# A change to a kernel

A Trainium2 kernel in Tile. Each change is traced through the code before it is run; then its result is given, and at the end why.

## The inputs

From the reference program:

~~~python
D_MODEL = 1024
BATCH = 1
SEQ = 2048
DEPTH = 1
DEC_BATCH = 1
DEC_SEQ = 1024
PAST_LEN = 128
CONV_WIDTH = 512
CONV_KERNEL = 31
N_HEADS = 4
HEAD_DIM = 64
V_DIM = 2 * HEAD_DIM
ATTN_WIDTH = N_HEADS * V_DIM
QK_WIDTH = N_HEADS * 2 * HEAD_DIM
ROPE_THETA = 10000.0
Q_BLOCK = 128
ALPHA = (2.0 * DEPTH) ** 0.25
BETA = (8.0 * DEPTH) ** -0.25
LN_EPS = 1e-5
SPLIT_SIZES = (CONV_WIDTH, CONV_WIDTH, CONV_WIDTH,
               QK_WIDTH, QK_WIDTH, ATTN_WIDTH,
               ATTN_WIDTH,
               D_MODEL, D_MODEL)
IN_WIDTH = sum(SPLIT_SIZES)
SPLIT_POINTS = tuple(int(v) for v in np.cumsum(SPLIT_SIZES)[:-1])
kernel_name = "hybrid_conformer_diffattn_encoder"
_first_inputs = setup_inputs
_narrow_inputs = setup_inputs
~~~

The reference program's inputs, by name, type and shape:

~~~text
x_prompt: float32 [1, 2048, 1024]
x_sample: float32 [1, 1024, 1024]
w_in: float32 [1, 1024, 5632]
b_in: float32 [1, 5632]
conv_dw: float32 [1, 31, 512]
conv_dw_b: float32 [1, 512]
conv_ln_g: float32 [1, 512]
conv_ln_b: float32 [1, 512]
w_conv_proj: float32 [1, 512, 1024]
b_conv_proj: float32 [1, 1024]
lam_q1: float32 [1, 64]
lam_k1: float32 [1, 64]
lam_q2: float32 [1, 64]
lam_k2: float32 [1, 64]
subln_g: float32 [1, 128]
w_attn_o: float32 [1, 512, 1024]
w_out: float32 [1, 1024, 1024]
b_out: float32 [1, 1024]
ln_g: float32 [1, 1024]
ln_b: float32 [1, 1024]
~~~

## The kernel

This version passes the check below.

~~~python
import math
from contextlib import ExitStack
import numpy as np
import concourse.bass as bass
import concourse.tile as tile
from concourse import mybir
from concourse._compat import with_exitstack
F32 = mybir.dt.float32
F32R = mybir.dt.float32r
AF = mybir.ActivationFunctionType
ALU = mybir.AluOpType
PSUM = bass.MemoryType.PSUM
DRAM = bass.MemoryType.DRAM
P = 128
DM = 1024
KT = DM // P
CW = 512
CT = CW // P
TAPS = 31
HALO = (TAPS - 1) // 2
NH = 4
HD = 64
TB = 1024
LENS = (2048, 1024)
LAM_INIT = 0.8 - 0.6 * math.exp(-0.3 * 0)
ALPHA = 2.0 ** 0.25
EPS = 1e-5
SCALE = 1.0 / math.sqrt(HD)
KAPPA = 2.0 ** -11
LAG = 13
ROOT_MAX = 1.8446742e19
GLU_A, GLU_B, CGATE, Q, K, V, AGATE, MCONV, MATTN = 0, 2, 4, 6, 8, 10, 12, 14, 18
@with_exitstack
def encoder_kernel(ctx: ExitStack, tc: tile.TileContext, t: dict):
    nc = tc.nc
    const = ctx.enter_context(tc.tile_pool(name="const", bufs=1))
    dram = ctx.enter_context(tc.tile_pool(name="dram", bufs=1, space=DRAM))
    def cload(name, shape, src=None):
        s = const.tile(shape, F32, name=name)
        nc.sync.dma_start(s, t[name] if src is None else src)
        return s
    bin_sb = cload("b_in_cols", [P, 44])
    dw_sb = cload("conv_dw", [P, CT, TAPS])
    cvec = cload("conv_vecs", [P, 3, CT])
    bcp = cload("b_conv_proj", [P, KT])
    subg = cload("subln_g", [P, 1])
    ident = cload("ident", [P, P])
    lamv = cload("lam", [P, 4, HD], bass.AP(
        tensor=t["lam"].tensor, offset=t["lam"].offset, ap=[[0, P], [HD, 4], [1, HD]]))
    ones_c = const.tile([P, P], F32, name="ones_c")
    nc.vector.memset(ones_c, 1.0 / CW)
    ones1 = const.tile([P, P], F32, name="ones1")
    nc.vector.memset(ones1, 1.0)
    eps_t = const.tile([P, 1], F32, name="eps_t")
    nc.vector.memset(eps_t, EPS)
    zeros = const.tile([P, HALO], F32, name="zeros")
    nc.vector.memset(zeros, 0.0)
    lprod = const.tile([P, 2, HD], F32, name="lprod")
    nc.vector.tensor_mul(lprod, lamv[:, 0:4:2, :], lamv[:, 1:4:2, :])
    lsum = const.tile([P, 2], F32, name="lsum")
    nc.vector.reduce_sum(lsum, lprod, axis=mybir.AxisListType.X)
    nc.vector.tensor_scalar_min(lsum, lsum, 85.0)
    lexp = const.tile([P, 2], F32, name="lexp")
    nc.scalar.activation(lexp, lsum, AF.Exp)
    neglam = const.tile([P, 1], F32, name="neglam")
    nc.vector.tensor_sub(neglam, lexp[:, 1:2], lexp[:, 0:1])
    nc.vector.tensor_scalar_add(neglam, neglam, -LAM_INIT)
    nc.vector.tensor_scalar(neglam, neglam, 1e30, -1e30, op0=ALU.min, op1=ALU.max)
    lscale = const.tile([P, 1], F32, name="lscale")
    nc.vector.tensor_scalar(lscale, neglam, -1.0, 1.0, op0=ALU.mult, op1=ALU.max)
    nc.vector.tensor_max(lscale, lscale, neglam)
    nc.vector.reciprocal(lscale, lscale)
    kscale = const.tile([P, 1], F32, name="kscale")
    nc.vector.tensor_scalar_mul(kscale, lscale, KAPPA)
    thr = const.tile([P, 1], F32, name="thr")
    nc.vector.tensor_scalar_mul(thr, lscale, ROOT_MAX)
    nc.vector.tensor_mul(thr, thr, thr)
    epsl = const.tile([P, 1], F32, name="epsl")
    nc.vector.tensor_scalar_mul(epsl, lscale, math.sqrt(EPS))
    nc.vector.tensor_mul(epsl, epsl, epsl)
    nc.vector.tensor_scalar_max(epsl, epsl, 1e-35)
    gsub = const.tile([P, 1], F32, name="gsub")
    nc.vector.tensor_scalar_mul(gsub, subg, 1.0 - LAM_INIT)
    qd, kd, vd, sd, ud, cgd, agd, mcd, mad, ogd = ([] for _ in range(10))
    for g, L in enumerate(LENS):
        qd.append([dram.tile([2, P, L], F32, name=f"qd{g}_{h}") for h in range(NH)])
        kd.append([dram.tile([2, P, L], F32, name=f"kd{g}_{h}") for h in range(NH)])
        vd.append(dram.tile([2, L // P, P, CW], F32, name=f"vd{g}"))
        sd.append([dram.tile([P, L], F32, name=f"sd{g}_{i}") for i in range(CT)])
        ud.append([dram.tile([P, L + 2 * HALO], F32, name=f"ud{g}_{i}") for i in range(CT)])
        cgd.append([dram.tile([P, L], F32, name=f"cgd{g}_{i}") for i in range(CT)])
        agd.append([dram.tile([P, L], F32, name=f"agd{g}_{i}") for i in range(CT)])
        mcd.append([dram.tile([P, L], F32, name=f"mcd{g}_{i}") for i in range(KT)])
        mad.append([dram.tile([P, L], F32, name=f"mad{g}_{i}") for i in range(KT)])
        ogd.append([dram.tile([P, L], F32, name=f"ogd{g}_{i}") for i in range(NH)])
    def split(pool, tag, src, shape, bufs, lo_engine=None):
        hi = pool.tile(shape, F32R, name=tag + "h", bufs=bufs)
        lo = pool.tile(shape, F32R, name=tag + "l", bufs=bufs)
        nc.scalar.activation(hi, src, AF.Copy)
        (lo_engine or nc.vector).tensor_sub(lo, src, hi.bitcast(F32))
        return hi, lo
    def mm3(ps, a, b, first, last):
        (ah, al), (bh, bl) = a, b
        nc.tensor.matmul(ps, ah, bh, start=first, stop=False)
        nc.tensor.matmul(ps, al, bh, start=False, stop=False)
        nc.tensor.matmul(ps, ah, bl, start=False, stop=last)
    with ExitStack() as st:
        pool = lambda **k: st.enter_context(tc.tile_pool(reuse_waits="tile", **k))
        xp = pool(name="a_x", bufs=9)
        wp = pool(name="a_w", bufs=2)
        ev = pool(name="a_ev", bufs=2)
        psA = pool(name="a_ps", bufs=7, space=PSUM)
        psB = pool(name="a_ps2", bufs=1, space=PSUM)
        bv = ev.tile([P, CW], F32, name="bv", bufs=1)
        nc.sync.dma_start(bv, bass.AP(tensor=t["b_v"].tensor, offset=t["b_v"].offset, ap=[[0, P], [1, CW]]))
        def load_raw(src):
            raw = ev.tile([P, TB], F32, name="raw", bufs=4)
            nc.sync.dma_start(raw, src)
            return raw
        def load_w(c):
            hi = wp.tile([P, KT, 256], F32R, name="wh")
            lo = wp.tile([P, KT, 256], F32R, name="wl")
            for i in range(2):
                raw = load_raw(t["w_in"][c, :, 4 * i:4 * i + 4])
                ph, pl = hi[:, 4 * i:4 * i + 4], lo[:, 4 * i:4 * i + 4]
                raw = raw.rearrange("p (k f) -> p k f", f=256)
                nc.scalar.activation(ph, raw, AF.Copy)
                nc.gpsimd.tensor_sub(pl, raw, ph.bitcast(F32))
            return hi, lo
        def conv_chunk(g, n):
            t0 = n * 512
            acc = ev.tile([P, CT, 512], F32, name="acc", bufs=1)
            us = []
            for c in range(CT):
                u = ev.tile([P, 512 + 2 * HALO], F32, name="uc", bufs=3)
                nc.sync.dma_start(u, ud[g][c][:, t0:t0 + 512 + 2 * HALO])
                for k in range(TAPS):
                    src = u[:, k:k + 512]
                    if k == 0:
                        nc.vector.tensor_scalar(acc[:, c], src, dw_sb[:, c, 0:1], cvec[:, 0, c:c + 1],
                                                op0=ALU.mult, op1=ALU.add)
                    else:
                        nc.vector.scalar_tensor_tensor(acc[:, c], src, dw_sb[:, c, k:k + 1], acc[:, c],
                                                       op0=ALU.mult, op1=ALU.add)
                    yield
            sm = ev.tile([P, 512], F32, name="cvtmp", bufs=4)
            nc.gpsimd.tensor_add(sm, acc[:, 0], acc[:, 1])
            sm2 = ev.tile([P, 512], F32, name="cvtmp", bufs=4)
            nc.gpsimd.tensor_add(sm2, acc[:, 2], acc[:, 3])
            nc.gpsimd.tensor_add(sm, sm, sm2)
            yield
            mean = psB.tile([P, 512], F32, name="psB")
            nc.tensor.matmul(mean, ones_c, sm, start=True, stop=True)
            for c in range(CT):
                nc.vector.tensor_sub(acc[:, c], acc[:, c], mean)
                yield
            for c in range(CT):
                s = ev.tile([P, 512], F32, name="cvsq", bufs=2)
                nc.scalar.activation(s, acc[:, c], AF.Square)
                if c == 0:
                    q2 = s
                else:
                    nc.gpsimd.tensor_add(s, q2, s)
                    q2 = s
            yield
            var = psB.tile([P, 512], F32, name="psB")
            nc.tensor.matmul(var, ones_c, q2, start=True, stop=True)
            sd_ = ev.tile([P, 512], F32, name="cvtmp", bufs=4)
            nc.scalar.activation(sd_, var, AF.Sqrt, bias=eps_t)
            rs = ev.tile([P, 512], F32, name="cvtmp", bufs=4)
            nc.vector.reciprocal(rs, sd_)
            for _ in range(5):
                yield
            for c in range(CT):
                nc.vector.tensor_mul(acc[:, c], acc[:, c], rs)
                sg = ev.tile([P, 512], F32, name="cvsq", bufs=2)
                nc.scalar.activation(sg, acc[:, c], AF.Sigmoid, bias=cvec[:, 2, c:c + 1], scale=cvec[:, 1, c:c + 1])
                nc.vector.tensor_scalar(acc[:, c], acc[:, c], cvec[:, 1, c:c + 1], cvec[:, 2, c:c + 1],
                                        op0=ALU.mult, op1=ALU.add)
                nc.gpsimd.tensor_mul(acc[:, c], acc[:, c], sg)
                nc.sync.dma_start(sd[g][c][:, t0:t0 + 512], acc[:, c])
                yield
        convs = []
        def pump(n):
            while n and convs:
                if next(convs[0], "end") == "end":
                    convs.pop(0)
                else:
                    n -= 1
        order = []
        for i in range(2):
            order += [GLU_B + i, GLU_A + i]
        order += [K, K + 1, Q, Q + 1, V, V + 1, CGATE, CGATE + 1, AGATE, AGATE + 1]
        order += list(range(MCONV, MCONV + 4)) + list(range(MATTN, MATTN + 4))
        def etile(name="ev", shape=(P, 512), bufs=9, dt=F32):
            return ev.tile(list(shape), dt, name=name, bufs=bufs)
        def esplit(src):
            hi, lo = etile(dt=F32R), etile(dt=F32R)
            nc.scalar.activation(hi, src, AF.Copy)
            nc.vector.tensor_sub(lo, src, hi.bitcast(F32))
            return hi.bitcast(F32), lo.bitcast(F32)
        class Block:
            pass
        def evac(B, c, j, n, ps):
            g, f = B.g, 2 * c + j
            bias = bin_sb[:, f:f + 1]
            r0 = n * 512
            t0 = B.b * TB + r0
            if c in (GLU_B, GLU_B + 1):
                s = etile("glub", bufs=4)
                nc.scalar.activation(s, ps, AF.Sigmoid, bias=bias)
                B.glub[j, n] = s
            elif c in (GLU_A, GLU_A + 1):
                s = B.glub[j, n]
                nc.vector.scalar_tensor_tensor(s, ps, bias, s, op0=ALU.add, op1=ALU.mult)
                nc.sync.dma_start(ud[g][2 * (c - GLU_A) + j][:, HALO + t0:HALO + t0 + 512], s)
            elif c in (CGATE, CGATE + 1, AGATE, AGATE + 1):
                s, s2 = etile(), etile()
                nc.scalar.activation(s, ps, AF.Sigmoid, bias=bias)
                nc.vector.scalar_tensor_tensor(s2, ps, bias, s, op0=ALU.add, op1=ALU.mult)
                dst = cgd if c < AGATE else agd
                i = 2 * (c - (CGATE if c < AGATE else AGATE)) + j
                nc.sync.dma_start(dst[g][i][:, t0:t0 + 512], s2)
            elif c >= MCONV:
                s = etile()
                nc.scalar.activation(s, ps, AF.Sigmoid, bias=bias)
                dst, i = (mcd, 2 * (c - MCONV) + j) if c < MATTN else (mad, 2 * (c - MATTN) + j)
                nc.sync.dma_start(dst[g][i][:, t0:t0 + 512], s)
            else:
                h = 2 * (c - (Q if c < K else K)) + j
                q, sw = etile(), etile()
                nc.scalar.activation(q, ps, AF.Identity, bias=bias)
                for a in range(4):
                    d = a ^ 1
                    nc.sync.dma_start(sw[d * 32:(d + 1) * 32], q[a * 32:(a + 1) * 32])
                nc.gpsimd.tensor_mul(q, q, B.cos[:, r0:r0 + 512])
                nc.gpsimd.tensor_mul(sw, sw, B.sin[:, r0:r0 + 512])
                nc.gpsimd.tensor_add(q, q, sw)
                qh, ql = esplit(q)
                dst = qd if c < K else kd
                nc.sync.dma_start(dst[g][h][0, :, t0:t0 + 512], qh)
                nc.sync.dma_start(dst[g][h][1, :, t0:t0 + 512], ql)
        def evac_v(B, c, tt, ps):
            o = (c - V) * 256
            vt, vh, vl = (etile("v", (P, 256), 6, d) for d in (F32, F32R, F32R))
            nc.vector.tensor_add(vt, ps, bv[:, o:o + 256])
            nc.scalar.activation(vh, vt, AF.Copy)
            nc.vector.tensor_sub(vl, vt, vh.bitcast(F32))
            nc.sync.dma_start(vd[B.g][0, B.b * 8 + tt, :, o:o + 256], vh.bitcast(F32))
            nc.sync.dma_start(vd[B.g][1, B.b * 8 + tt, :, o:o + 256], vl.bitcast(F32))
        def load_x(bi, k, raw):
            hi = xp.tile([P, TB], F32R, name="xh")
            lo = xp.tile([P, TB], F32R, name="xl")
            nc.scalar.activation(hi, raw, AF.Copy)
            nc.vector.tensor_sub(lo, raw, hi.bitcast(F32))
            return hi, lo
        def start_block(bi):
            B = Block()
            B.bi, (B.g, B.b) = bi, blocks[bi]
            B.xs, B.glub = [], {}
            L = LENS[B.g]
            p0 = B.b * TB
            B.cos, B.sin = etile("cos", (P, TB), 1), etile("sin", (P, TB), 1)
            nc.sync.dma_start(B.cos, t["cos"][:, p0:p0 + TB])
            nc.sync.dma_start(B.sin, t["sin"][:, p0:p0 + TB])
            if B.b == 0:
                for c in range(CT):
                    nc.sync.dma_start(ud[B.g][c][:, 0:HALO], zeros)
                    nc.sync.dma_start(ud[B.g][c][:, HALO + L:], zeros)
            return B
        blocks = [(0, 0), (0, 1), (1, 0)]
        seq = [(bi, c) for bi in range(len(blocks)) for c in order]
        B = start_block(0)
        ws = [load_w(seq[0][1])]
        for k in range(KT):
            B.xs.append(load_x(0, k, load_raw(t["xT"][0, :, k, :])))
        for si, (bi, c) in enumerate(seq):
            w = ws.pop(0)
            last, first = c == order[-1], c == order[0]
            if si + 1 < len(seq):
                ws.append(load_w(seq[si + 1][1]))
            rate = 3 if bi == 0 else 5
            mm = lambda ps, j, n, k: mm3(ps, [wx[:, k, j * P:(j + 1) * P] for wx in w],
                                         [xx[:, n * 512:(n + 1) * 512] for xx in B.xs[k]], k == 0, k == KT - 1)
            jn = [(j, n) for j in range(2) for n in range(2)]
            if c in (V, V + 1):
                for tt in range(TB // P):
                    ps = psA.tile([P, 512], F32, name="psA")
                    for k in range(KT):
                        mm3(ps[:, :256], [xx[:, tt * P:(tt + 1) * P] for xx in B.xs[k]],
                            [wx[:, k] for wx in w], k == 0, k == KT - 1)
                    evac_v(B, c, tt, ps[:, :256])
                    pump(rate // 2)
            elif last or first:
                nxt = []
                raws = [load_raw(t["xT"][bi + 1, :, k, :]) for k in range(2)] if last and bi + 1 < len(blocks) else []
                pss = {x: psA.tile([P, 512], F32, name="psA") for x in jn}
                for k in range(KT):
                    for j, n in jn:
                        mm(pss[j, n], j, n, k)
                    if raws:
                        nxt.append(load_x(bi + 1, k, raws[k]))
                        if k + 2 < KT:
                            raws.append(load_raw(t["xT"][bi + 1, :, k + 2, :]))
                for j, n in jn:
                    evac(B, c, j, n, pss[j, n])
                pump(4 * rate)
                if nxt:
                    B = start_block(bi + 1)
                    B.xs = nxt
            else:
                for j, n in jn:
                    ps = psA.tile([P, 512], F32, name="psA")
                    for k in range(KT):
                        mm(ps, j, n, k)
                    evac(B, c, j, n, ps)
                    pump(rate)
            if c == GLU_A + 1:
                todo = [0, 1] if B.g else ([0] if B.b == 0 else [1, 2, 3])
                convs += [conv_chunk(B.g, n) for n in todo]
        pump(10 ** 6)
    with ExitStack() as st:
        kvp = st.enter_context(tc.tile_pool(name="b_kv", bufs=2))
        ep = st.enter_context(tc.tile_pool(name="b_e", bufs=7))
        ap_ = st.enter_context(tc.tile_pool(name="b_at", bufs=4))
        sm = st.enter_context(tc.tile_pool(name="b_sm", bufs=4))
        psS = st.enter_context(tc.tile_pool(name="b_s", bufs=2, space=PSUM))
        psT = st.enter_context(tc.tile_pool(name="b_t", bufs=2, space=PSUM))
        psO = st.enter_context(tc.tile_pool(name="b_o", bufs=1, space=PSUM))
        psM = st.enter_context(tc.tile_pool(name="b_m", bufs=1, space=PSUM))
        def load_kv(g, h):
            L = LENS[g]
            km, vv = [], []
            for c in range(2):
                kk = kvp.tile([P, 2048], F32R, name="km", bufs=4)
                for i in range(2):
                    nc.sync.dma_start(kk.bitcast(F32)[i * HD:(i + 1) * HD, :L], kd[g][h][i, c * HD:(c + 1) * HD, :])
                km.append(kk)
            for i in range(2):
                vx = kvp.tile([P, 16, P], F32R, name="vv", bufs=4)
                nc.sync.dma_start(vx.bitcast(F32)[:, :L // P, :],
                                  vd[g][i, :, :, h * P:(h + 1) * P].rearrange("t p e -> p t e"))
                vv.append(vx)
            return km, vv
        def load_q(g, h, q0):
            qt = []
            for c in range(2):
                for i in range(2):
                    qq = kvp.tile([P, 256], F32R, name=f"qq{c}{i}", bufs=2)
                    for r in range(2):
                        nc.sync.dma_start(qq.bitcast(F32)[r * HD:(r + 1) * HD, :],
                                          qd[g][h][i, c * HD:(c + 1) * HD, q0:q0 + 256])
                    qt.append(qq)
            return qt
        class Head:
            def __init__(self, g, h):
                self.g, self.h, self.L = g, h, LENS[g]
                self.km, self.vv = load_kv(g, h)
                self.osb = kvp.tile([P, 2048], F32, name="osb", bufs=2)
                self.stats = sm.tile([P, 2, 16], F32, name="stats", bufs=3)
        def scores(hd, pair):
            L, qp = hd.L, pair["qp"]
            qt = load_q(hd.g, hd.h, qp * 256)
            nh = L // 1024
            for j in range(2):
                es, ss = [], []
                for c in range(2):
                    e = ep.tile([P, 2048], F32, name="e")
                    mx = sm.tile([P, 2], F32, name="mx")
                    for hf in range(nh):
                        s = psS.tile([P, 1024], F32, name="s")
                        for n in range(2):
                            k0 = hf * 1024 + n * 512
                            for i in range(2):
                                nc.tensor.matmul(s[:, n * 512:(n + 1) * 512], qt[2 * c + i][:, j * P:(j + 1) * P],
                                                 hd.km[c][:, k0:k0 + 512], start=i == 0, stop=i == 1)
                        nc.vector.tensor_scalar(e[:, hf * 1024:(hf + 1) * 1024], s, -SCALE,
                                                mx[:, hf - 1:hf] if hf else None,
                                                op0=ALU.mult, op1=ALU.min, accum_out=mx[:, hf:hf + 1])
                        if hf == nh - 1:
                            sc = hd.stats[:, 1, qp * 2 + j:qp * 2 + j + 1] if c == 0 else sm.tile([P, 1], F32, name="ssum")
                            nc.scalar.activation(e[:, :L], e[:, :L], AF.Exp, bias=mx[:, nh - 1:nh], scale=-1.0,
                                                 accum_out=sc)
                            es.append(e)
                            ss.append(sc)
                            if c == 1:
                                cc = sm.tile([P, 1], F32, name="cc")
                                nc.vector.reciprocal(cc, ss[1])
                                nc.vector.scalar_tensor_tensor(cc, ss[0], neglam, cc, op0=ALU.mult, op1=ALU.mult)
                                nc.gpsimd.tensor_scalar(es[1][:, :L], es[1][:, :L], cc, 0.0, op0=ALU.mult, op1=ALU.add)
                                nc.gpsimd.tensor_add(es[0][:, :L], es[0][:, :L], es[1][:, :L])
                                pair["a"].append(es[0])
                        yield
        def weighted(hd, pair):
            aa, qp = pair["a"], pair["qp"]
            q0, NKT = qp * 256, hd.L // P
            ops = psO.tile([P, 256], F32, name="ops")
            for kg in range(NKT // 2):
                tp = psT.tile([P, 2, 256], F32, name="tp")
                for i in range(2):
                    for j in range(2):
                        kt = kg * 2 + i
                        nc.tensor.transpose(tp[:, i, j * P:(j + 1) * P], aa[j][:, kt * P:(kt + 1) * P], ident)
                ah = ap_.tile([P, 2, 256], F32R, name="ah")
                al = ap_.tile([P, 2, 256], F32R, name="al")
                nc.scalar.activation(ah, tp, AF.Copy)
                nc.vector.tensor_sub(al, tp, ah.bitcast(F32))
                for i in range(2):
                    kt = kg * 2 + i
                    mm3(ops, (hd.vv[0][:, kt], hd.vv[1][:, kt]), (ah[:, i], al[:, i]), kt == 0, kt == NKT - 1)
                if kg == NKT // 2 - 1:
                    nc.scalar.activation(hd.osb[:, q0:q0 + 256], ops, AF.Copy)
                    sq = sm.tile([P, 256], F32, name="sq", bufs=2)
                    nc.scalar.activation(sq, hd.osb[:, q0:q0 + 256], AF.Square, scale=kscale)
                    ms = psM.tile([P, 512], F32, name="ms")
                    for j in range(2):
                        nc.tensor.matmul(ms[:, j:j + 1], sq[:, j * P:(j + 1) * P], ones1[:, 0:1], start=True, stop=True)
                    nc.vector.tensor_copy(hd.stats[:, 0, qp * 2:qp * 2 + 2], ms[:, 0:2])
                    if pair["last"]:
                        norm(hd)
                yield
        def norm(hd):
            stats, nq = hd.stats, hd.L // P
            s0, s1 = stats[:, 0, :nq], stats[:, 1, :nq]
            nc.vector.reciprocal(s1, s1)
            for _ in range(2):
                nc.vector.scalar_tensor_tensor(s0, s1, 1.0 / KAPPA, s0, op0=ALU.mult, op1=ALU.mult)
            sdv = sm.tile([P, 16], F32, name="sdv", bufs=2)
            nc.vector.tensor_scalar(sdv[:, :nq], s0, 1.0 / P, epsl, op0=ALU.mult, op1=ALU.add)
            nc.vector.reciprocal(sdv[:, :nq], sdv[:, :nq])
            nc.vector.tensor_scalar(s0, s0, thr, lscale, op0=ALU.is_le, op1=ALU.mult)
            nc.vector.tensor_mul(s1, s1, s0)
            rr = sm.tile([P, 16], F32, name="rr", bufs=2)
            nc.scalar.activation(rr[:, :nq], sdv[:, :nq], AF.Sqrt)
            nc.vector.tensor_mul(rr[:, :nq], rr[:, :nq], s1)
            for b4 in range(nq // 4):
                rb = psM.tile([P, 512], F32, name="ms")
                for j in range(4):
                    qi = b4 * 4 + j
                    dg = sm.tile([P, P], F32, name="dg", bufs=2)
                    nc.gpsimd.tensor_scalar(dg, ident, rr[:, qi:qi + 1], 0.0, op0=ALU.mult, op1=ALU.add)
                    nc.tensor.matmul(rb[:, j * P:(j + 1) * P], ones1, dg, start=True, stop=True)
                og = sm.tile([P, 512], F32, name="og", bufs=2)
                nc.vector.scalar_tensor_tensor(og, hd.osb[:, b4 * 512:(b4 + 1) * 512], gsub, rb, op0=ALU.mult,
                                               op1=ALU.mult)
                nc.sync.dma_start(ogd[hd.g][hd.h][:, b4 * 512:(b4 + 1) * 512], og)
        def chain(kind, todo):
            for hd, pair in todo:
                if isinstance(hd, list):
                    if len(hd) == 2:
                        hd.append(Head(*hd))
                    hd = hd[2]
                yield from kind(hd, pair)
        todo = []
        for g, L in enumerate(LENS):
            for h in range(NH):
                hd = [g, h]
                todo += [(hd, {"qp": qp, "a": [], "last": qp == L // 256 - 1}) for qp in range(L // 256)]
        first, second = chain(scores, todo), chain(weighted, todo)
        step = 0
        while True:
            more = next(first, "end") != "end"
            step += 1
            if step > LAG:
                if next(second, "end") == "end":
                    break
    with ExitStack() as st:
        wr = st.enter_context(tc.tile_pool(name="c_w", bufs=1))
        io = st.enter_context(tc.tile_pool(name="c_io", bufs=2))
        mp = st.enter_context(tc.tile_pool(name="c_m", bufs=1))
        psY = st.enter_context(tc.tile_pool(name="c_y", bufs=4, space=PSUM))
        psZ = st.enter_context(tc.tile_pool(name="c_z", bufs=4, space=PSUM))
        def load_res(name, nk):
            hi = wr.tile([P, nk, DM], F32R, name=name + "_h")
            lo = wr.tile([P, nk, DM], F32R, name=name + "_l")
            for k in range(nk):
                raw = io.tile([P, DM], F32, name="xr", bufs=5)
                nc.sync.dma_start(raw, t[name][:, k, :])
                nc.scalar.activation(hi[:, k], raw, AF.Copy)
                nc.gpsimd.tensor_sub(lo[:, k], raw, hi[:, k].bitcast(F32))
            return hi, lo
        def bload(name):
            s = wr.tile([P, DM], F32, name=name + "_b")
            nc.sync.dma_start(s, bass.AP(tensor=t[name].tensor, offset=t[name].offset, ap=[[0, P], [1, DM]]))
            return s
        wc = load_res("w_conv_proj", CT)
        wo = load_res("w_attn_o", NH)
        bo, lg, lb = bload("b_out"), bload("ln_g"), bload("ln_b")
        for g, L in enumerate(LENS):
            for b in range(L // 512):
                t0 = b * 512
                uh, og = [], []
                for i in range(CT):
                    for d1, d2, dst, tg in ((sd, cgd, uh, "u"), (ogd, agd, og, "o")):
                        x1 = io.tile([P, 512], F32, name="x1")
                        nc.sync.dma_start(x1, d1[g][i][:, t0:t0 + 512])
                        x2 = io.tile([P, 512], F32, name="x2")
                        nc.sync.dma_start(x2, d2[g][i][:, t0:t0 + 512])
                        nc.vector.tensor_mul(x1, x1, x2)
                        dst.append(split(mp, tg, x1, [P, 512], 4))
                mg = []
                for f in range(KT):
                    yc = psY.tile([P, 512], F32, name="y")
                    for k in range(CT):
                        mm3(yc, (wc[0][:, k, f * P:(f + 1) * P], wc[1][:, k, f * P:(f + 1) * P]), uh[k],
                            k == 0, k == CT - 1)
                    ya = psY.tile([P, 512], F32, name="y")
                    for k in range(NH):
                        mm3(ya, (wo[0][:, k, f * P:(f + 1) * P], wo[1][:, k, f * P:(f + 1) * P]), og[k],
                            k == 0, k == NH - 1)
                    mc = io.tile([P, 512], F32, name="mc")
                    nc.sync.dma_start(mc, mcd[g][f][:, t0:t0 + 512])
                    ma = io.tile([P, 512], F32, name="ma")
                    nc.sync.dma_start(ma, mad[g][f][:, t0:t0 + 512])
                    nc.vector.scalar_tensor_tensor(mc, yc, bcp[:, f:f + 1], mc, op0=ALU.add, op1=ALU.mult)
                    nc.vector.tensor_mul(ma, ya, ma)
                    nc.gpsimd.tensor_add(mc, mc, ma)
                    mg.append(split(mp, "m", mc, [P, 512], KT + 1))
                xrs, bsts = [], []
                for tt in range(4):
                    r0 = (0 if g == 0 else LENS[0]) + t0 + tt * P
                    xr = io.tile([P, DM], F32, name="xr", bufs=5)
                    nc.sync.dma_start(xr, t["x"][r0:r0 + P, :])
                    nc.vector.scalar_tensor_tensor(xr, xr, ALPHA, bo, op0=ALU.mult, op1=ALU.add)
                    xrs.append(xr)
                    bsts.append(io.tile([P, 2, 6], F32, name="bst", bufs=5))
                for n in range(2):
                    zs = [psZ.tile([P, 512], F32, name="z") for _ in range(4)]
                    for k in range(KT):
                        raw = io.tile([P, 512], F32, name="zraw")
                        nc.sync.dma_start(raw, t["w_out"][:, k, n * 512:(n + 1) * 512])
                        wzt = split(io, "z", raw, [P, 512], 3, nc.gpsimd)
                        mh, ml = mg[k]
                        for tt in range(4):
                            mm3(zs[tt], (mh[:, tt * P:(tt + 1) * P], ml[:, tt * P:(tt + 1) * P]), wzt, k == 0, k == KT - 1)
                    for tt in range(4):
                        xr = xrs[tt]
                        nc.vector.tensor_add(xr[:, n * 512:(n + 1) * 512], xr[:, n * 512:(n + 1) * 512], zs[tt])
                        nc.vector.bn_stats(bsts[tt][:, n], xr[:, n * 512:(n + 1) * 512])
                for tt in range(4):
                    xr, bst = xrs[tt], bsts[tt]
                    mv = io.tile([P, 4], F32, name="mv")
                    nc.vector.bn_aggr(mv[:, 0:2], bst)
                    nc.scalar.activation(mv[:, 2:3], mv[:, 1:2], AF.Sqrt, bias=eps_t)
                    nc.vector.reciprocal(mv[:, 2:3], mv[:, 2:3])
                    nc.vector.scalar_tensor_tensor(mv[:, 3:4], mv[:, 0:1], -1.0, mv[:, 2:3], op0=ALU.mult, op1=ALU.mult)
                    nc.scalar.activation(xr, xr, AF.Identity, bias=mv[:, 3:4], scale=mv[:, 2:3])
                    nc.vector.tensor_mul(xr, xr, lg)
                    nc.vector.tensor_add(xr, xr, lb)
                    nc.sync.dma_start(t["y"][g][t0 + tt * P:t0 + (tt + 1) * P, :], xr)
def _rope_tables():
    pos = np.arange(2048, dtype=np.float32)
    inv = (np.float32(1.0) / np.power(np.float32(10000.0), np.arange(0, HD, 2, dtype=np.float32) / np.float32(HD)))
    ang = (pos[None, :] * inv.astype(np.float32)[:, None]).astype(np.float32)
    c, s = np.cos(ang), np.sin(ang)
    cos = np.concatenate([c, c, c, c], axis=0)
    sin = np.concatenate([-s, s, -s, s], axis=0)
    return np.ascontiguousarray(cos, np.float32), np.ascontiguousarray(sin, np.float32)
def kernel(x_prompt, x_sample, w_in, b_in, conv_dw, conv_dw_b, conv_ln_g, conv_ln_b, w_conv_proj, b_conv_proj,
           lam_q1, lam_k1, lam_q2, lam_k2, subln_g, w_attn_o, w_out, b_out, ln_g, ln_b):
    import concourse.bacc as _bacc
    from concourse.bass_utils import run_bass_kernel_spmd as _run
    f = lambda a: np.ascontiguousarray(np.asarray(a))
    x = np.concatenate([f(x_prompt)[0], f(x_sample)[0]], axis=0)
    cos, sin = _rope_tables()
    cols = lambda v: v.reshape(-1, P).T
    host = {
        "xT": x.reshape(3, TB, KT, P).transpose(0, 3, 2, 1),
        "x": x,
        "w_in": f(w_in)[0].reshape(KT, P, 22, 256).transpose(2, 1, 0, 3),
        "b_in_cols": cols(f(b_in)[0]),
        "b_v": f(b_in)[0][2560:3072].reshape(1, CW),
        "conv_dw": f(conv_dw)[0].T.reshape(CT, P, TAPS).transpose(1, 0, 2),
        "conv_vecs": np.stack([cols(f(v)[0]) for v in (conv_dw_b, conv_ln_g, conv_ln_b)], axis=1),
        "w_conv_proj": f(w_conv_proj)[0].reshape(CT, P, DM).transpose(1, 0, 2),
        "b_conv_proj": cols(f(b_conv_proj)[0]),
        "lam": np.concatenate([f(lam_q1), f(lam_k1), f(lam_q2), f(lam_k2)], axis=0).reshape(1, 4, HD),
        "subln_g": f(subln_g)[0].reshape(P, 1),
        "w_attn_o": f(w_attn_o)[0].reshape(NH, P, DM).transpose(1, 0, 2),
        "w_out": f(w_out)[0].reshape(KT, P, DM).transpose(1, 0, 2),
        "b_out": f(b_out), "ln_g": f(ln_g), "ln_b": f(ln_b),
        "cos": cos, "sin": sin, "ident": np.eye(P, dtype=np.float32),
    }
    nc = _bacc.Bacc("TRN2", target_bir_lowering=False, num_devices=1)
    arrays, t = {}, {}
    for name, a in host.items():
        a = np.ascontiguousarray(a)
        arrays["in_" + name] = a
        t[name] = nc.dram_tensor("in_" + name, a.shape, mybir.dt.from_np(a.dtype), kind="ExternalInput").ap()
    t["y"] = [nc.dram_tensor(f"out_{g}", (L, DM), F32, kind="ExternalOutput").ap() for g, L in enumerate(LENS)]
    with tile.TileContext(nc) as tc:
        encoder_kernel(tc, t)
    r = _run(nc, [arrays], core_ids=[0])
    return tuple(r.results[0][f"out_{g}"].reshape(1, L, DM) for g, L in enumerate(LENS))
~~~

## The check

Each version is built for the chip and then run in the instruction-level simulator with its race detector on. The run must end, and the outputs must be finite and agree with the reference within bounds. A version can fail by a data race, a semaphore race, a deadlock, NaN or inf, wrong values, a read of memory that it has not written, or a refusal by the build. The simulator fills memory that was never written with NaN and refuses most reads of bytes that still belong to an earlier tile. Tile gives a tile its slot at its first write; tiles of one tag take their slots in the order in which the code first writes them, while other ready work may be reordered; a deadlock over slots is found when the kernel is built. The race detector takes semaphore waits and drains, with what follows from them, as order. Queue order serves between TensorE's matmuls and transposes, except in the row-tile case below; on another engine it does not order a compute instruction's write after an earlier compute instruction's read, whatever the distance. It also counts as data races, when nothing orders them, two engines on one PSUM bank and 32-partition quadrant, reads included; two matmuls from different row tiles of one tiling mode into one bank and quadrant; and two Pool instructions in which different Q7 cores both read or both write the same 16 partitions, the cores being counted from each operand's start partition. A wait on an engine's compute instruction covers its earlier compute instructions. Most reads of SBUF or PSUM bytes last written under another tensor's name are refused, padding included.

## Change 1, to the kernel above

~~~diff
--- before.py
+++ after.py
@@ -27,7 +27,8 @@
 EPS = 1e-5
 SCALE = 1.0 / math.sqrt(HD)
 KAPPA = 2.0 ** -11
-LAG = 13
+LAGS = (6, 4)
+NST = NH * sum(LENS) // P
 ROOT_MAX = 1.8446742e19
 GLU_A, GLU_B, CGATE, Q, K, V, AGATE, MCONV, MATTN = 0, 2, 4, 6, 8, 10, 12, 14, 18
 @with_exitstack
@@ -51,6 +52,8 @@
     nc.vector.memset(ones_c, 1.0 / CW)
     ones1 = const.tile([P, P], F32, name="ones1")
     nc.vector.memset(ones1, 1.0)
+    ones_r = const.tile([P, P], F32R, name="ones_r")
+    nc.vector.tensor_copy(ones_r, ones1)
     eps_t = const.tile([P, 1], F32, name="eps_t")
     nc.vector.memset(eps_t, EPS)
     zeros = const.tile([P, HALO], F32, name="zeros")
@@ -228,15 +231,15 @@
                 nc.sync.dma_start(dst[g][i][:, t0:t0 + 512], s)
             else:
                 h = 2 * (c - (Q if c < K else K)) + j
-                q, sw = etile(), etile()
+                q, sw, qc = etile(), etile(), etile()
                 nc.scalar.activation(q, ps, AF.Identity, bias=bias)
+                nc.vector.scalar_tensor_tensor(qc, ps, bias, B.cos[:, r0:r0 + 512], op0=ALU.add, op1=ALU.mult)
                 for a in range(4):
                     d = a ^ 1
                     nc.sync.dma_start(sw[d * 32:(d + 1) * 32], q[a * 32:(a + 1) * 32])
-                nc.gpsimd.tensor_mul(q, q, B.cos[:, r0:r0 + 512])
                 nc.gpsimd.tensor_mul(sw, sw, B.sin[:, r0:r0 + 512])
-                nc.gpsimd.tensor_add(q, q, sw)
-                qh, ql = esplit(q)
+                nc.gpsimd.tensor_add(qc, qc, sw)
+                qh, ql = esplit(qc)
                 dst = qd if c < K else kd
                 nc.sync.dma_start(dst[g][h][0, :, t0:t0 + 512], qh)
                 nc.sync.dma_start(dst[g][h][1, :, t0:t0 + 512], ql)
@@ -319,15 +322,17 @@
                 todo = [0, 1] if B.g else ([0] if B.b == 0 else [1, 2, 3])
                 convs += [conv_chunk(B.g, n) for n in todo]
         pump(10 ** 6)
+    stats = const.tile([P, 2, NST], F32, name="stats")
+    col0 = [h * LENS[0] // P for h in range(NH)], [NH * LENS[0] // P + h * LENS[1] // P for h in range(NH)]
     with ExitStack() as st:
-        kvp = st.enter_context(tc.tile_pool(name="b_kv", bufs=2))
-        ep = st.enter_context(tc.tile_pool(name="b_e", bufs=7))
-        ap_ = st.enter_context(tc.tile_pool(name="b_at", bufs=4))
-        sm = st.enter_context(tc.tile_pool(name="b_sm", bufs=4))
-        psS = st.enter_context(tc.tile_pool(name="b_s", bufs=2, space=PSUM))
-        psT = st.enter_context(tc.tile_pool(name="b_t", bufs=2, space=PSUM))
-        psO = st.enter_context(tc.tile_pool(name="b_o", bufs=1, space=PSUM))
-        psM = st.enter_context(tc.tile_pool(name="b_m", bufs=1, space=PSUM))
+        pool = lambda **k: st.enter_context(tc.tile_pool(reuse_waits="tile", **k))
+        kvp = pool(name="b_kv", bufs=2)
+        ep = pool(name="b_e", bufs=8)
+        ap_ = pool(name="b_at", bufs=3)
+        sm = pool(name="b_sm", bufs=4)
+        psS = pool(name="b_s", bufs=2, space=PSUM)
+        psT = pool(name="b_t", bufs=2, space=PSUM)
+        psO = pool(name="b_o", bufs=2, space=PSUM)
         def load_kv(g, h):
             L = LENS[g]
             km, vv = [], []
@@ -342,128 +347,146 @@
                                   vd[g][i, :, :, h * P:(h + 1) * P].rearrange("t p e -> p t e"))
                 vv.append(vx)
             return km, vv
-        def load_q(g, h, q0):
-            qt = []
-            for c in range(2):
+        class Pair:
+            def __init__(self, g, h, qp):
+                self.g, self.h, self.qp, self.L = g, h, qp, LENS[g]
+                self.steps, self.lag = self.L // 256, LAGS[g]
+                self.scored, self.e, self.mx = 0, {}, {}
+                self.col = col0[g][h] + 2 * qp
+            def load(self, kv):
+                self.km, self.vv = kv
+                self.qt = []
+                for c in range(2):
+                    for i in range(2):
+                        qq = kvp.tile([P, 256], F32R, name=f"qq{c}{i}", bufs=2)
+                        for r in range(2):
+                            nc.sync.dma_start(qq.bitcast(F32)[r * HD:(r + 1) * HD, :],
+                                              qd[self.g][self.h][i, c * HD:(c + 1) * HD, self.qp * 256:self.qp * 256 + 256])
+                        self.qt.append(qq)
+        def score(p, j, c, hf):
+            if hf == 0:
+                p.e[j, c] = ep.tile([P, 2048], F32, name="e")
+                p.mx[j, c] = sm.tile([P, 2], F32, name="mx")
+            mx = p.mx[j, c]
+            s = psS.tile([P, 1024], F32, name="s")
+            for n in range(2):
+                k0 = hf * 1024 + n * 512
                 for i in range(2):
-                    qq = kvp.tile([P, 256], F32R, name=f"qq{c}{i}", bufs=2)
-                    for r in range(2):
-                        nc.sync.dma_start(qq.bitcast(F32)[r * HD:(r + 1) * HD, :],
-                                          qd[g][h][i, c * HD:(c + 1) * HD, q0:q0 + 256])
-                    qt.append(qq)
-            return qt
-        class Head:
-            def __init__(self, g, h):
-                self.g, self.h, self.L = g, h, LENS[g]
-                self.km, self.vv = load_kv(g, h)
-                self.osb = kvp.tile([P, 2048], F32, name="osb", bufs=2)
-                self.stats = sm.tile([P, 2, 16], F32, name="stats", bufs=3)
-        def scores(hd, pair):
-            L, qp = hd.L, pair["qp"]
-            qt = load_q(hd.g, hd.h, qp * 256)
-            nh = L // 1024
+                    nc.tensor.matmul(s[:, n * 512:(n + 1) * 512], p.qt[2 * c + i][:, j * P:(j + 1) * P],
+                                     p.km[c][:, k0:k0 + 512], start=i == 0, stop=i == 1)
+            nc.vector.tensor_scalar(p.e[j, c][:, hf * 1024:(hf + 1) * 1024], s, -SCALE,
+                                    mx[:, hf - 1:hf] if hf else None, op0=ALU.mult, op1=ALU.min,
+                                    accum_out=mx[:, hf:hf + 1])
+        def soften(p, j, c):
+            nh = p.L // 1024
+            e = p.e[j, c][:, :p.L]
+            if c == 0:
+                sc = stats[:, 1, p.col + j:p.col + j + 1]
+            else:
+                sc = sm.tile([P, 1], F32, name="ssum")
+            nc.scalar.activation(e, e, AF.Exp, bias=p.mx[j, c][:, nh - 1:nh], scale=-1.0, accum_out=sc)
+            return sc
+        def combine(p, j, sc):
+            e, e0 = p.e[j, 1][:, :p.L], p.e[j, 0][:, :p.L]
+            cc = sm.tile([P, 1], F32, name="cc")
+            nc.vector.reciprocal(cc, sc)
+            nc.gpsimd.tensor_mul(cc, cc, stats[:, 1, p.col + j:p.col + j + 1])
+            nc.gpsimd.tensor_scalar(e, e, cc, neglam, op0=ALU.mult, op1=ALU.mult)
+            nc.gpsimd.tensor_add(e0, e0, e)
+        def turn(p, kg):
+            tp = psT.tile([P, 2, 256], F32, name="tp")
+            for i in range(2):
+                for j in range(2):
+                    kt = kg * 2 + i
+                    nc.tensor.transpose(tp[:, i, j * P:(j + 1) * P], p.e[j, 0][:, kt * P:(kt + 1) * P], ident)
+            ah = ap_.tile([P, 2, 256], F32R, name="ah")
+            nc.scalar.activation(ah, tp, AF.Copy)
+            return tp, ah
+        def rest(tp, ah):
+            al = ap_.tile([P, 2, 256], F32R, name="al")
+            nc.vector.tensor_sub(al, tp, ah.bitcast(F32))
+            return al
+        def product(p, kg, ah, al):
+            if kg == 0:
+                p.ops = psO.tile([P, 512], F32, name="ops")
+            for i in range(2):
+                kt = kg * 2 + i
+                mm3(p.ops[:, :256], (p.vv[0][:, kt], p.vv[1][:, kt]), (ah[:, i], al[:, i]), kt == 0, kt == p.L // P - 1)
+        def squares(p):
+            ot = sm.tile([P, 256], F32, name="ot", bufs=2)
+            nc.scalar.activation(ot, p.ops[:, :256], AF.Copy)
+            nc.sync.dma_start(ogd[p.g][p.h][:, p.qp * 256:p.qp * 256 + 256], ot)
+            sq = sm.tile([P, 256], F32, name="sq", bufs=2)
+            nc.scalar.activation(sq, ot, AF.Square, scale=kscale)
+            return sq
+        def sums(p, sq):
             for j in range(2):
-                es, ss = [], []
-                for c in range(2):
-                    e = ep.tile([P, 2048], F32, name="e")
-                    mx = sm.tile([P, 2], F32, name="mx")
-                    for hf in range(nh):
-                        s = psS.tile([P, 1024], F32, name="s")
-                        for n in range(2):
-                            k0 = hf * 1024 + n * 512
-                            for i in range(2):
-                                nc.tensor.matmul(s[:, n * 512:(n + 1) * 512], qt[2 * c + i][:, j * P:(j + 1) * P],
-                                                 hd.km[c][:, k0:k0 + 512], start=i == 0, stop=i == 1)
-                        nc.vector.tensor_scalar(e[:, hf * 1024:(hf + 1) * 1024], s, -SCALE,
-                                                mx[:, hf - 1:hf] if hf else None,
-                                                op0=ALU.mult, op1=ALU.min, accum_out=mx[:, hf:hf + 1])
-                        if hf == nh - 1:
-                            sc = hd.stats[:, 1, qp * 2 + j:qp * 2 + j + 1] if c == 0 else sm.tile([P, 1], F32, name="ssum")
-                            nc.scalar.activation(e[:, :L], e[:, :L], AF.Exp, bias=mx[:, nh - 1:nh], scale=-1.0,
-                                                 accum_out=sc)
-                            es.append(e)
-                            ss.append(sc)
+                nc.tensor.matmul(p.ops[:, 256 + j:257 + j], sq[:, j * P:(j + 1) * P], ones1[:, 0:1], start=True, stop=True)
+            nc.vector.tensor_copy(stats[:, 0, p.col:p.col + 2], p.ops[:, 256:258])
+        pairs = [Pair(g, h, qp) for g in range(2) for h in range(NH) for qp in range(LENS[g] // 256)]
+        todo, ready, now = [], [], 0
+        for p in pairs:
+            todo += [(p, j, c, hf) for j in range(2) for c in range(2) for hf in range(p.L // 1024)]
+            now += p.steps
+            ready += [(now + p.lag + i, p, i) for i in range(p.steps)]
+        eng = mybir.EngineType
+        with tc.manual_schedule(engines={eng.PE, eng.DVE, eng.Activation, eng.Pool}):
+            now, kv, before, later = 0, {}, None, []
+            pairs[0].load(load_kv(0, 0))
+            for x in pairs[:1]:
+                kv[x.g, x.h] = (x.km, x.vv)
+            while todo or ready or before or later:
+                now += 1
+                due, later = later, []
+                if todo:
+                    p, j, c, hf = todo.pop(0)
+                    if (j, c, hf) == (0, 0, 0):
+                        nxt = pairs.index(p) + 1
+                        if nxt < len(pairs):
+                            x = pairs[nxt]
+                            if (x.g, x.h) not in kv:
+                                kv[x.g, x.h] = load_kv(x.g, x.h)
+                            x.load(kv[x.g, x.h])
+                    score(p, j, c, hf)
+                    if hf == p.L // 1024 - 1:
+                        def f(p=p, j=j, c=c):
+                            sc = soften(p, j, c)
                             if c == 1:
-                                cc = sm.tile([P, 1], F32, name="cc")
-                                nc.vector.reciprocal(cc, ss[1])
-                                nc.vector.scalar_tensor_tensor(cc, ss[0], neglam, cc, op0=ALU.mult, op1=ALU.mult)
-                                nc.gpsimd.tensor_scalar(es[1][:, :L], es[1][:, :L], cc, 0.0, op0=ALU.mult, op1=ALU.add)
-                                nc.gpsimd.tensor_add(es[0][:, :L], es[0][:, :L], es[1][:, :L])
-                                pair["a"].append(es[0])
-                        yield
-        def weighted(hd, pair):
-            aa, qp = pair["a"], pair["qp"]
-            q0, NKT = qp * 256, hd.L // P
-            ops = psO.tile([P, 256], F32, name="ops")
-            for kg in range(NKT // 2):
-                tp = psT.tile([P, 2, 256], F32, name="tp")
-                for i in range(2):
-                    for j in range(2):
-                        kt = kg * 2 + i
-                        nc.tensor.transpose(tp[:, i, j * P:(j + 1) * P], aa[j][:, kt * P:(kt + 1) * P], ident)
-                ah = ap_.tile([P, 2, 256], F32R, name="ah")
-                al = ap_.tile([P, 2, 256], F32R, name="al")
-                nc.scalar.activation(ah, tp, AF.Copy)
-                nc.vector.tensor_sub(al, tp, ah.bitcast(F32))
-                for i in range(2):
-                    kt = kg * 2 + i
-                    mm3(ops, (hd.vv[0][:, kt], hd.vv[1][:, kt]), (ah[:, i], al[:, i]), kt == 0, kt == NKT - 1)
-                if kg == NKT // 2 - 1:
-                    nc.scalar.activation(hd.osb[:, q0:q0 + 256], ops, AF.Copy)
-                    sq = sm.tile([P, 256], F32, name="sq", bufs=2)
-                    nc.scalar.activation(sq, hd.osb[:, q0:q0 + 256], AF.Square, scale=kscale)
-                    ms = psM.tile([P, 512], F32, name="ms")
-                    for j in range(2):
-                        nc.tensor.matmul(ms[:, j:j + 1], sq[:, j * P:(j + 1) * P], ones1[:, 0:1], start=True, stop=True)
-                    nc.vector.tensor_copy(hd.stats[:, 0, qp * 2:qp * 2 + 2], ms[:, 0:2])
-                    if pair["last"]:
-                        norm(hd)
-                yield
-        def norm(hd):
-            stats, nq = hd.stats, hd.L // P
-            s0, s1 = stats[:, 0, :nq], stats[:, 1, :nq]
-            nc.vector.reciprocal(s1, s1)
-            for _ in range(2):
-                nc.vector.scalar_tensor_tensor(s0, s1, 1.0 / KAPPA, s0, op0=ALU.mult, op1=ALU.mult)
-            sdv = sm.tile([P, 16], F32, name="sdv", bufs=2)
-            nc.vector.tensor_scalar(sdv[:, :nq], s0, 1.0 / P, epsl, op0=ALU.mult, op1=ALU.add)
-            nc.vector.reciprocal(sdv[:, :nq], sdv[:, :nq])
-            nc.vector.tensor_scalar(s0, s0, thr, lscale, op0=ALU.is_le, op1=ALU.mult)
-            nc.vector.tensor_mul(s1, s1, s0)
-            rr = sm.tile([P, 16], F32, name="rr", bufs=2)
-            nc.scalar.activation(rr[:, :nq], sdv[:, :nq], AF.Sqrt)
-            nc.vector.tensor_mul(rr[:, :nq], rr[:, :nq], s1)
-            for b4 in range(nq // 4):
-                rb = psM.tile([P, 512], F32, name="ms")
-                for j in range(4):
-                    qi = b4 * 4 + j
-                    dg = sm.tile([P, P], F32, name="dg", bufs=2)
-                    nc.gpsimd.tensor_scalar(dg, ident, rr[:, qi:qi + 1], 0.0, op0=ALU.mult, op1=ALU.add)
-                    nc.tensor.matmul(rb[:, j * P:(j + 1) * P], ones1, dg, start=True, stop=True)
-                og = sm.tile([P, 512], F32, name="og", bufs=2)
-                nc.vector.scalar_tensor_tensor(og, hd.osb[:, b4 * 512:(b4 + 1) * 512], gsub, rb, op0=ALU.mult,
-                                               op1=ALU.mult)
-                nc.sync.dma_start(ogd[hd.g][hd.h][:, b4 * 512:(b4 + 1) * 512], og)
-        def chain(kind, todo):
-            for hd, pair in todo:
-                if isinstance(hd, list):
-                    if len(hd) == 2:
-                        hd.append(Head(*hd))
-                    hd = hd[2]
-                yield from kind(hd, pair)
-        todo = []
-        for g, L in enumerate(LENS):
-            for h in range(NH):
-                hd = [g, h]
-                todo += [(hd, {"qp": qp, "a": [], "last": qp == L // 256 - 1}) for qp in range(L // 256)]
-        first, second = chain(scores, todo), chain(weighted, todo)
-        step = 0
-        while True:
-            more = next(first, "end") != "end"
-            step += 1
-            if step > LAG:
-                if next(second, "end") == "end":
-                    break
+                                later.append(lambda: combine(p, j, sc))
+                        due.append(f)
+                for _ in range(2):
+                    cur = None
+                    if ready and ready[0][0] <= now:
+                        _, w, kg = ready.pop(0)
+                        cur = w, kg, *turn(w, kg)
+                    if before:
+                        product(*before)
+                        w, kg = before[:2]
+                        if kg == w.steps - 1:
+                            sq = squares(w)
+                            later.append(lambda w=w, sq=sq: sums(w, sq))
+                        before = None
+                    if cur:
+                        w, kg, tp, ah = cur
+                        before = w, kg, ah, rest(tp, ah)
+                    if not (ready and ready[0][0] < now):
+                        break
+                for f in due:
+                    f()
+    s0, s1 = stats[:, 0], stats[:, 1]
+    nc.vector.reciprocal(s1, s1)
+    for _ in range(2):
+        nc.vector.scalar_tensor_tensor(s0, s1, 1.0 / KAPPA, s0, op0=ALU.mult, op1=ALU.mult)
+    rr = const.tile([P, NST], F32, name="rr")
+    nc.vector.tensor_scalar(rr, s0, 1.0 / P, epsl, op0=ALU.mult, op1=ALU.add)
+    nc.vector.reciprocal(rr, rr)
+    nc.vector.tensor_scalar(s0, s0, thr, lscale, op0=ALU.is_le, op1=ALU.mult)
+    nc.vector.tensor_mul(s1, s1, s0)
+    nc.scalar.activation(rr, rr, AF.Sqrt)
+    nc.vector.tensor_mul(rr, rr, s1)
+    rrh = const.tile([P, NST], F32R, name="rrh")
+    nc.vector.tensor_copy(rrh, rr)
+    nc.vector.tensor_sub(rr, rr, rrh.bitcast(F32))
     with ExitStack() as st:
         wr = st.enter_context(tc.tile_pool(name="c_w", bufs=1))
         io = st.enter_context(tc.tile_pool(name="c_io", bufs=2))
@@ -496,7 +519,18 @@
                         nc.sync.dma_start(x1, d1[g][i][:, t0:t0 + 512])
                         x2 = io.tile([P, 512], F32, name="x2")
                         nc.sync.dma_start(x2, d2[g][i][:, t0:t0 + 512])
-                        nc.vector.tensor_mul(x1, x1, x2)
+                        if tg == "u":
+                            nc.vector.tensor_mul(x1, x1, x2)
+                        else:
+                            rb = psZ.tile([P, 512], F32, name="z")
+                            for n, r in enumerate((rrh.bitcast(F32), rr)):
+                                dg = io.tile([P, 4, P], F32R, name="dg")
+                                for j in range(4):
+                                    qi = col0[g][i] + 4 * b + j
+                                    nc.gpsimd.tensor_scalar(dg[:, j], ident, r[:, qi:qi + 1], 0.0, op0=ALU.mult, op1=ALU.add)
+                                nc.tensor.matmul(rb, ones_r, dg.rearrange("p a b -> p (a b)"), start=n == 0, stop=n == 1)
+                            nc.vector.scalar_tensor_tensor(x1, x1, gsub, x2, op0=ALU.mult, op1=ALU.mult)
+                            nc.vector.tensor_mul(x1, x1, rb)
                         dst.append(split(mp, tg, x1, [P, 512], 4))
                 mg = []
                 for f in range(KT):
~~~

### Trace

1. Hunks, in order.
 - `LAGS = (6, 4)` and `NST = NH * sum(LENS) // P` (4*3072/128 = 96) replace `LAG`.
 - `ones_r`, an F32R [P, P] const.
 - RoPE: third `ev` tile `qc`, written by VectorE from `ps`.
 - `stats` [P, 2, 96] in `const`; `col0` column bases.
 - Phase B pools: `reuse_waits="tile"`, tag `e` with bufs=8, `ah`/`al` with bufs=3, `ops` with bufs=2, `psM` gone.
 - `Pair`, `score`, `soften`, `combine`, `turn`, `rest`, `product`, `squares`, `sums`, and a driver under `manual_schedule` for PE, DVE, Activation and Pool.
 - Norm moved to one pass over `stats`, with `rr` and `rrh`.
 - Phase C: tags `dg` and `z`, with the broadcast of `rr` by matmul.

2. RoPE. `qc` = (ps + bias) * cos. ScalarE still writes `q` and the four DMAs fill all of `sw` from it. The Pool multiply and add follow. Five `ev` tiles (`q, sw, qc, qh, ql`) fit in nine slots. ScalarE and VectorE both read `ps`. Could they collide in its bank? The Trainium skill's PSUM page names the collision, and the Tile notes say same-bank pairs of two engines within one tensor are serialized. Closed.

3. Space. PSUM: `s` is 4 KiB per partition, 2 banks x 2 = 4; `tp` is 1 bank x 2; `ops` is 1 bank x 2. Total 8 banks, exactly full. SBUF in phase B: `e` 64 KiB, `km` 32, `vv` 32, `qq` 8, `ah`/`al` 12, and a few KiB of `sm`. This is about 155 KiB beside a small `const`, well below the limit.

4. `stats` coverage. `col0` gives 0, 16, 32, 48 for g=0 and 64, 72, 80, 88 for g=1. `p.col = col0 + 2*qp`; row 1 is written by `accum_out` for c == 0 and row 0 by `sums`. The last pair has g=1, h=3, qp=3, so its columns are 94 and 95. All 96 columns are written before the norm reads them.

5. `ops` bank. The product group covers columns 0..255 and closes at `kt == p.L // P - 1`. `sums` then uses `start=True` at columns 256 and 257, which clears bits and not data. Column 257's start comes after column 256 is complete, so no sum is lost. ScalarE reads `ops[:, :256]` before `sq` exists, and `sums` needs `sq`. Closed.

6. Closures. `f` binds p, j, c by default arguments. `lambda: combine(p, j, sc)` closes over the locals of that call. `later` is looked up when `f` runs, after `due, later = later, []`. So `soften` runs at the end of the step that finishes the score, and `combine` at the end of the next step.

7. Ready times for g=0. Pair k is scored at now = 8k+1..8k+8 and turned at 8k+14..8k+21. Its `e` tiles are first written at 8k+1, +3, +5, +7. `e[0,1]` is last read by `combine` at 8k+5 and `e[1,1]` at 8k+9. `e[j,0]` is last read by the turn at 8k+21. At now=21, before the turn: pair 0 holds 2, pair 1 holds 2, pair 2 holds e00, e01, e10. That makes 7 of 8. The steady state for g=0 is safe given slots from a free pool.

8. The change of group. Pair 31 (the last of g=0) is scored at 249..256 and turned at 262..269. g=1 pairs have 4 score steps, each taking a fresh `e`. Pair 32: 257..260, pair 33: 261..264, pair 34: 265..268. Pair 32's entries carry 264..267 but stand behind pair 31's in the FIFO `ready`. Does the two-trip loop help early? It repeats only if `ready[0][0] < now`. At 262 the head after the pop is 263, and so on up to 268, where it is 269. The first second trip is at 269, when the head is (264, pair 32, 0). So nothing is caught up before 269.

9. Slots of `e` across that stretch, taken at the score, before turn and combine:
 - 257: p30 2, p31 3, p32 1 = 6.
 - 259: 2+2+3 = 7. 260: 7.
 - 261: p30 2 (its last turn is later in 261), p31 2, p32 3 (e11 combined at the end of 261), p33 1 = 8.
 - 262: p31 2, p32 2, p33 2 = 6. 263 and 264: 7.
 - 265: p31 2, p32 2, p33 3, p34 1 = 8.
 - 266: p31 2, p32 2, p33 2, p34 e00 and e01 = 8.
 - 267: the score of p34 (1, 0) needs a new `e`. Held are p31 e00/e10 (until the turn at 269), p32 e00/e10 (no turn yet), p33 e00/e10, p34 e00, and p34 e01 (until `combine` at the end of 267). Eight are held and a ninth is asked for.

10. Can another instruction free one? The nearest release is p34 e01. Its `combine` starts with `nc.vector.reciprocal(cc, sc)` on VectorE, issued after the `tensor_scalar` of score 267, which is the instruction wanting the slot. `manual_schedule` names DVE, so code order is taken to hold there, and the skill's PSUM page calls the VectorE queue strict FIFO. The Pool instructions need that `cc`.

11. The other release is p31's, through the transposes of kg=7 on PE at 269. PE passes score 267 (the `s` slot of 265 is free), turn 267 and `product` of 266's tiles. At 268 it passes the score and the turn, then meets `product` for the tiles of 267. That needs `al` from `rest` at 267, which sits on VectorE behind the blocked `tensor_scalar`. PE stops before the transposes of 269. Both exits lead back to the blocked write, so the cycle is closed.

12. Would a different slot policy rescue it? Nine tiles are live at once in code order and both releases are queued behind the ninth's write, so no assignment to 8 slots works. A rotating policy would only block earlier. Only reordering on VectorE would avoid it, and that engine is listed as manual. The old code had 7 slots without the manual block, so the transposes could move ahead.

13. Remaining places, briefly. `km`/`vv` loads wait only for heads two back; the load at 269 waits for p31's product, while its scores begin at 273. `ops` slots are freed by `sums` one step later, before the third use. In phase C `dg` is F32R for both operands with `ones_r`; `rr` is split into `rrh` and a remainder; `z` takes one slot of 4 and is released by the multiply. No fault found there.

14. Weighing. The one fault found is the ninth `e` tile at now=267 with 8 slots, independent of timing so long as the manual engines keep code order. It would be met while the kernel is built, before any value is computed. The residual doubt is how `manual_schedule` treats a blocked allocation, whose body is not printed. The forecast is a deadlock over slots.

Verdict before the run: it deadlocks (chance of passing: 10 in 100).

### Result

The version deadlocked.

~~~text
DeadlockException: Deadlock detected!
Tile vv_18242 (needed by I-18243, InstDMACopy from kernel.py::346) is waiting for a slot of tag 'vv' (without tag= or offset=, a tile's tag is its name) of pool 'b_kv' (bufs=4); all of that tag's slots are held by vv_15936, vv_15938, vv_17650, vv_17652.
Tile km_18846 (needed by I-18847, InstDMACopy from kernel.py::342) is waiting for a slot of tag 'km' (without tag= or offset=, a tile's tag is its name) of pool 'b_kv' (bufs=4); all of that tag's slots are held by km_17644, km_17647, km_18236, km_18239.
Tile qq00_18444 (needed by I-18445, InstDMACopy from kernel.py::363) is waiting for a slot of tag 'qq00' (without tag= or offset=, a tile's tag is its name) of pool 'b_kv' (bufs=2); all of that tag's slots are held by qq00_18116, qq00_18246.
Tile qq01_18447 (needed by I-18448, InstDMACopy from kernel.py::363) is waiting for a slot of tag 'qq01' (without tag= or offset=, a tile's tag is its name) of pool 'b_kv' (bufs=2); all of that tag's slots are held by qq01_18119, qq01_18249.
Tile e_18182 (needed by I-18189, InstTensorScalarPtr from kernel.py::377) is waiting for a slot of tag 'e' (without tag= or offset=, a tile's tag is its name) of pool 'b_e' (bufs=8); all of that tag's slots are held by e_17666, e_17762, e_17879, e_17933, e_17999, e_18058, e_18128, e_18157.
Tile qq10_18450 (needed by I-18451, InstDMACopy from kernel.py::363) is waiting for a slot of tag 'qq10' (without tag= or offset=, a tile's tag is its name) of pool 'b_kv' (bufs=2); all of that tag's slots are held by qq10_18122, qq10_18252.
Tile qq11_18453 (needed by I-18454, InstDMACopy from kernel.py::363) is waiting for a slot of tag 'qq11' (without tag= or offset=, a tile's tag is its name) of pool 'b_kv' (bufs=2); all of that tag's slots are held by qq11_18125, qq11_18255.
If the tiles on a line above must be live at the same time, raise bufs= for their tag or give some of them another tag.
  line 625, in kernel: with tile.TileContext(nc) as tc:
~~~

## Trying a fix

Step 9 found this fault: `e_18182`, wanted at kernel.py::377, is the ninth tile at now=267, with all 8 slots of `b_e` held. The waiting `vv`, `km` and `qq` loads follow from the halt. A repair must cover step 269 too, where code order holds ten.

~~~diff
--- before.py
+++ after.py
@@ -328,5 +328,5 @@
         pool = lambda **k: st.enter_context(tc.tile_pool(reuse_waits="tile", **k))
         kvp = pool(name="b_kv", bufs=2)
-        ep = pool(name="b_e", bufs=8)
+        ep = pool(name="b_e", bufs=10)
         ap_ = pool(name="b_at", bufs=3)
         sm = pool(name="b_sm", bufs=4)
~~~

At the scores of 267, 268, 269 and 271 the live `e` tiles number 9, 9, 10 and 9; afterwards the backlog is gone and at most 8 are live. Ten slots cover this. They add 16 KiB, about 176 KiB in the phase with the constants. `tp`, `ah` and `ops` also free their slots during the double trips. The main doubt is phase C, where `dg` brings the total near 207 KiB of about 208. Chance of passing: 82 in 100.

The patched version passed the check.

The run confirms that ten slots let the build finish and that nothing hidden behind the halt fails; the patched version was not run on a chip. The patch cures the fault at the cost of 16 KiB, with no added order. "the backlog is gone" is false: from 274 on, turns still come one step late. Giving nine slots was not tried. Ten is the count in code order at 269, not a proven minimum: the transposes there that free pair 31's tiles are on PE and do not stand behind that step's write to `e`.

## Why change 1 failed

The deciding rule comes from the message and the code: a tile holds its slot until its last access, here a read, and when all slots of the tag are held, at least one of those accesses must not be queued, directly or through other engines, behind the write that waits for a slot. `manual_schedule` keeps code order on DVE and PE, so both releases stood behind the blocked write. Before the change no such block held these engines, and the transposes that free tag `e` could move ahead.

On a chip. The build stops while the instructions are being ordered, so no program exists and nothing reaches a chip.

The trace in hindsight. The forecast was right, and steps 8 to 11 decided it. The message bears out the count of step 9: e_18128 and e_18157 follow qq11_18125, the load made with pair 34's first score, so e_18182 is that pair's third tile. Step 13's wait of the load at 269 shows as vv_18242. Steps 10 and 12 rested on `manual_schedule` keeping code order, whose body is not printed; the result settles step 14's doubt about a blocked allocation there. Step 12's remark that a rotating policy blocks earlier is not run. The patched version shows that this shortage was the one obstacle to passing.

To carry over. When a hand-ordered software pipeline over a fixed number of slots changes its work per item, count live tiles step by step across the change, not only in steady state. When all slots of a tag are held, check that the last access of at least one of those tiles is not queued, directly or through other engines, behind the write that needs a slot.
